# Two-layer encoder: gated feed-forward, windowed attention, depthwise convolution, output normalisation

A Trainium2 kernel in raw Bass, and a series of changes to it. Each change is traced through the code, then its result is given.

The activations stay in SBUF as `x`, eight chunks of 128 channels by 512 tokens, and each layer runs a feed-forward block, a mixing block with attention and convolution, and a second feed-forward block. Weight tiles pass through a ring of four slots: the sync engine loads `stage`, the scalar engine writes the high part `w_hi` (`hi_made`), the pool engine writes the remainder `w_lo` (`split`), and the tensor engine frees the slot (`used`). The gate, up and input products with the activations are triples of matmuls over high and low parts, `xs_hi` and `xs_lo`, whose chunks are counted by `x_hi_made` and `x_split`. Before the first layer a prologue scales `x` by `gain0` and forms the first `xs_hi` and `xs_lo`. All order between engines comes from semaphores that only count upwards, with most wait values computed from the layer `l` and a slot, turn or chunk number.

## The inputs

The reference program's inputs, by name, type and shape:

~~~text
x: float32 [1, 512, 1024]
ffn1_norm: float32 [2, 1024]
ffn1_w_gate: float32 [2, 1024, 2816]
ffn1_w_up: float32 [2, 1024, 2816]
ffn1_w_down: float32 [2, 2816, 1024]
mix_norm: float32 [2, 1024]
w_in: float32 [2, 1024, 1792]
conv_w: float32 [2, 31, 512]
conv_b: float32 [2, 512]
conv_ln_g: float32 [2, 512]
conv_ln_b: float32 [2, 512]
attn_sink: float32 [2, 8]
out_norm_conv: float32 [2, 512]
out_norm_attn: float32 [2, 512]
w_out: float32 [2, 1024, 1024]
ffn2_norm: float32 [2, 1024]
ffn2_w_gate: float32 [2, 1024, 2816]
ffn2_w_up: float32 [2, 1024, 2816]
ffn2_w_down: float32 [2, 2816, 1024]
final_norm: float32 [1024]
~~~

## The kernel

This version passes the check below. Parts that the changes do not touch are left out, as marked.

~~~python
import math
from contextlib import ExitStack
import numpy as np
import concourse.bass as bass
from concourse import mybir
P = 128
D_MODEL, SEQ, DEPTH, D_FF = 1024, 512, 2, 2816
D_CONV, CONV_WIDTH, HEAD_DIM = 512, 31, 64
N_Q_HEADS, N_KV_HEADS = 8, 2
GROUP = N_Q_HEADS // N_KV_HEADS
CONV_PAD = CONV_WIDTH // 2
EPS = 1e-6
MASKED = 1e30
ND = D_MODEL // P
NF = D_FF // P
NC = D_CONV // P
NB = SEQ // P
RING = 4
LINE = 64
BANKS = 4
DOWN = (6, 6, 5, 5)
assert sum(DOWN) == NF
IN_TILES = ["g0", "a0", "g1", "a1", "g2", "a2", "g3", "a3", "k", "q0", "q1", "q2", "q3", "v"]
IN_SLOTS = [(t,) for t in range(12)] + [(12, 0), (12, 1), (13, 0), (13, 1)]
IN_BANKS = [0, 1, 4, 5]
FIRST_BANKS = [4, 5, 6, 7, 1, 2, 3]
BY_VECTOR = 6
FFN_SLOTS, MIX_SLOTS = 2 * NF + 4 * ND, 24
LAYER_SLOTS = 2 * FFN_SLOTS + MIX_SLOTS
FFN_TURNS, MIX_TURNS = 2 * NF + ND, 24
LAYER_TURNS = 2 * FFN_TURNS + MIX_TURNS
OUT_A_TURN, OUT_C_TURN = 16, 24
SCALED = [t for t, name in enumerate(IN_TILES) if name[0] in "gkq"]
assert LAYER_SLOTS % RING == 0 and LAYER_TURNS % BANKS == 0
STATS = ["ffn1", "mix", "mean", "var", "attn", "conv", "ffn2"]
ROOTS = [s for s in STATS if s != "mean"]
BY_TOKEN = ["var", "attn", "conv"]
G_MIX, G_FFN2, G_NEXT = 0, 8, 16
CONV_W = 24
CONV_B = CONV_W + NC * CONV_WIDTH
LN_G, LN_B, G_CONV, G_ATTN = CONV_B + 4, CONV_B + 8, CONV_B + 12, CONV_B + 16
SINK = CONV_B + 20
N_PAR = SINK + N_Q_HEADS
ALU = mybir.AluOpType
ACT = mybir.ActivationFunctionType
# ... lines 46 to 48 left out
def keys_of(b):
    first = max(0, b - 1)
    return first, min(NB, b + 2) - first
def slope(kv, c):
    return 2.0 ** (-8.0 * (kv * GROUP + c + 1) / N_Q_HEADS)
FINAL_SPLIT = 5
FINAL_ORDER = list(range(FINAL_SPLIT, ND)) + list(range(FINAL_SPLIT))
PROBS = 3
N_GROUPS = 2 * NB
N_UNITS = N_GROUPS * GROUP
UNITS = [(g, c) for g in range(N_GROUPS) for c in range(GROUP)]
LEAD = 3 * GROUP
def attention_turns():
    turns = [("scores", *unit) for unit in UNITS[:LEAD]]
    for u, unit in enumerate(UNITS):
        turns.append(("turned", *unit))
        if u + LEAD < N_UNITS:
            turns.append(("scores", *UNITS[u + LEAD]))
    return {turn: n for n, turn in enumerate(turns)}
ATT = attention_turns()
ATT_BANK = [(6, 4, 5, 0)[k] if k < 4 else (6, 4, 5, 0)[k - 4] if k < 8 else (1, 6, 4, 5, 0)[(k - 8) % 5]
            for k in range(len(ATT))]
TURNS = list(ATT)
ATT_BEFORE = [next((TURNS[j] for j in range(k - 1, -1, -1) if ATT_BANK[j] == ATT_BANK[k]), None)
              for k in range(len(ATT))]
V_TAPS = 20
P_TAPS = CONV_WIDTH - V_TAPS
V_ORDER = ([(0, t) for t in range(8)]
# ... lines 77 to 80 left out
V_NO = {tap: n for n, tap in enumerate(V_ORDER)}
V_SPREAD = [0, 0, 4, 5, 6, 6, 6, 6, 5, 5, 5, 5, 3, 2]
P_SPREAD = [0, 0, 2, 3, 3, 3, 3, 3, 3, 3, 3, 2, 2, 2]
P_LATE = 12
LATE_TAPS = 20
assert len(V_NO) == NC * V_TAPS and sum(V_SPREAD) + 2 + LATE_TAPS == NC * V_TAPS
assert sum(P_SPREAD) + P_LATE == NC * P_TAPS
def encoder(nc, xT, first_gain, params, w_gu, w_down, w_in, w_out, out):
    with ExitStack() as ctx:
        def sb(name, shape, dt=F32, stack=ctx, align=32):
            return stack.enter_context(nc.sbuf_tensor(name, shape, dt, align_bytes=align))
        def sem(name):
            return ctx.enter_context(nc.semaphore(name))
# ... lines 94 to 145 left out
        LN_BANK = [6, 3, 6, 2]
        channel_sum = pool_taps
        gate_scale = odd_taps
        y_hi, y_lo = q_hi, q_lo
        with ExitStack() as region:
            result = sb("result", [P, ND, SEQ], F32, region)
            dist_int = sb("dist_int", [P, 3 * P], I32, region)
            dist_neg = sb("dist_neg", [P, 3 * P], F32, region)
        x_squares = result
        bank = [ctx.enter_context(nc.psum_tensor(f"bank{i}", [P, SEQ], F32)) for i in range(8)]
        side_bank = bank[7]
        conv_bank = [bank[2], bank[3]]
        landed = [sem(f"landed{i}") for i in range(RING)]
        gain_landed = sem("gain_landed")
        x_gained = sem("x_gained")
        x_high = sem("x_high")
        table_loaded = sem("table_loaded")
        x_landed = [sem(f"x_landed{i}") for i in range(4)]
        par_landed = sem("par_landed")
        hi_made = sem("hi_made")
        split = sem("split")
        used = sem("used")
        half_used = sem("half_used")
        evicted = sem("evicted")
        silu_made = sem("silu_made")
        h_made = sem("h_made")
        h_hi_made = sem("h_hi_made")
        h_split = sem("h_split")
        x_made = sem("x_made")
        x_half = sem("x_half")
        x_hi_made = sem("x_hi_made")
# ... lines 177 to 226 left out
        def slot_no(l, n):
            return l * LAYER_SLOTS + n
        def turn_no(l, n):
            return l * LAYER_TURNS + n
        def stat_no(l, name):
            return l * len(STATS) + STATS.index(name)
        def root_no(l, name):
            return l * len(ROOTS) + ROOTS.index(name)
        def spread_no(l, name):
            return l * len(BY_TOKEN) + BY_TOKEN.index(name)
        def scaled_no(l, t):
            return l * len(SCALED) + SCALED.index(t)
        def prep_no(l, which):
            return l * 3 + which
        def chunk(t, m):
            return t[:, m, :] if isinstance(m, int) else t[:, bass.ds(m, 1), :].rearrange("p o n -> p (o n)")
        def column(t, m):
            return t[:, m:m + 1] if isinstance(m, int) else t[:, bass.ds(m, 1)]
        FFNS = [(0, 0, 0, 0, "ffn1"), (FFN_SLOTS + MIX_SLOTS, FFN_TURNS + MIX_TURNS, NF, 2, "ffn2")]
        MIX_S, MIX_T = FFN_SLOTS, FFN_TURNS
        stat_bank = {"ffn1": side_bank, "mix": side_bank, "ffn2": side_bank, "attn": side_bank, "mean": bank[3], "var": bank[2], "conv": bank[3]}
        def gained_bank(m):
            return bank[FIRST_BANKS[m % len(FIRST_BANKS)]]
        def in_bank(t):
            return bank[IN_BANKS[t % BANKS]]
        def att_bank(turn, g, c):
            return bank[ATT_BANK[ATT[turn, g, c]]]
        V_SLOT = BANKS - 1
        block = ctx.enter_context(nc.Block())
        @block.sync
        def _(sp):
            def load(l, n, r, src, width):
                sp.wait_ge(split, slot_no(l, n) + 1)
                sp.dma_start(stage[:, r, 0:width], src).then_inc(landed[r], 16)
            def ffn_loads(l, which, base):
                with sp.Fori(0, 2 * NF // RING) as i:
                    for j in range(RING):
                        src = w_gu[bass.ds(l, 1), which, bass.ds(i * RING + j, 1)]
                        load(l, base + i * RING + j, j, src.rearrange("o t p n -> p (o t n)"), 8 * P)
                if which == 0:
                    sp.wait_ge(x_split, prep_no(l, 0) * ND + ND)
                    sp.dma_start(par[:], params[bass.ds(l, 1)].rearrange("o p n -> p (o n)")).then_inc(par_landed, 16)
                with sp.Fori(0, ND) as m:
# ... lines 270 to 294 left out
        def _(pool):
            pool.sem_inc(split, 1)
            nc.gpsimd.iota(dist_int[:], pattern=[[-1, 3 * P]], base=P, channel_multiplier=1).then_inc(consts_p, 1)
            nc.gpsimd.memset(ident[:], 0.0).then_inc(consts_p, 1)
            pool.wait_ge(consts_p, 2)
            nc.gpsimd.affine_select(out=ident[:], in_=ident[:], compare_op=ALU.not_equal, fill=1.0, base=0,
                                    pattern=[[-1, P]], channel_multiplier=1).then_inc(consts_p, 1)
            pool.wait_ge(consts_v, 3)
            nc.gpsimd.affine_select(out=dist[:], in_=dist[:], compare_op=ALU.is_ge, fill=MASKED, base=0,
                                    pattern=[[1, 3 * P]], channel_multiplier=-1).then_inc(consts_p, 1)
            pool.wait_ge(consts_p, 4)
            nc.gpsimd.affine_select(out=dist[:], in_=dist[:], compare_op=ALU.is_ge, fill=MASKED, base=2 * P,
                                    pattern=[[-1, 3 * P]], channel_multiplier=1).then_inc(consts_p, 1)
            def low(l, n, r):
                pool.wait_ge(hi_made, slot_no(l, n) + 1)
                nc.gpsimd.tensor_tensor(w_lo[:, r, :], stage[:, r, :], w_hi[:, r, :].bitcast(F32),
                                        ALU.subtract).then_inc(split, 1)
            def add_square(prep, m, first=False, of=sq):
                pool.wait_ge(squared, prep * ND + m + 1)
                if not first:
                    pool.wait_ge(sq_added, prep * ND + m)
                start = zero[:, 0:1].to_broadcast([P, SEQ])
                nc.gpsimd.tensor_tensor(sq_sum[:], start if first else sq_sum[:], of[:],
                                        ALU.add).then_inc(sq_added, 1)
            def ffn_steps(l, base, next_prep, last):
                with pool.Fori(0, NF // 2) as i:
                    for j in range(4):
                        low(l, base + i * 4 + j + RING, j)
                at = base + 2 * NF
                for j in range(4):
                    low(l, at + RING + j, j)
                add_square(next_prep, 0, first=True)
                with pool.Fori(1, ND - 1) as m:
                    for j in range(4):
                        low(l, at + m * 4 + RING + j, j)
                    add_square(next_prep, m)
                if not last:
                    for j in range(4):
                        low(l, at + ND * 4 + j, j)
                    add_square(next_prep, ND - 1)
            pool.wait_ge(small_made, 1)
            pool.wait_ge(x_landed[2], 16)
            pool.sem_inc(split, RING - 1)
            with pool.Fori(0, DEPTH) as l:
                for j in range(RING):
                    low(l, j, j)
                add_square(prep_no(l, 0), ND - 1)
                ffn_steps(l, 0, prep_no(l, 1), last=False)
                def mix_low(s):
                    low(l, MIX_S + s + RING, s % RING)
                def add_products(first, count):
                    for n in range(first, first + count):
                        c, t = divmod(n, P_TAPS)
                        if t == 0:
                            continue
                        add = n - c - 1
                        if t > 1:
                            pool.wait_ge(tap_added, l * NC * (P_TAPS - 1) + add)
                        pool.wait_ge(tap_product, l * NC * P_TAPS + n + 1)
                        nc.gpsimd.tensor_tensor(y_conv[:, c, :], y_conv[:, c, :], product[add % 3][:],
                                                ALU.add).then_inc(tap_added, 1)
                def diagonals(g):
                    pool.wait_ge(r_den_made, l * N_GROUPS + g + 1)
                    for c in range(GROUP):
                        if g:
                            pool.wait_ge(turned, l * N_UNITS + (g - 1) * GROUP + c + 1)
                        nc.gpsimd.tensor_tensor(diag[:, c, :], ident[:],
                                                r_den[:, g % PROBS, c:c + 1].to_broadcast([P, P]),
                                                ALU.mult).then_inc(diag_made, 1)
                def add_channel(c):
                    pool.wait_ge(taps_merged, l * NC + c + 1)
                    if c > 1:
                        pool.wait_ge(channels_added, l * (NC - 1) + c - 1)
                    nc.gpsimd.tensor_tensor(channel_sum[:], y_conv[:, 0, :] if c == 1 else channel_sum[:],
                                            y_conv[:, c, :], ALU.add).then_inc(channels_added, 1)
                def add_channel_squares():
                    for c in range(1, NC):
                        pool.wait_ge(y_squared, l * 3 * NC + c + 1)
                        if c > 1:
                            pool.wait_ge(squares_added, l * (NC - 1) + c - 1)
                        nc.gpsimd.tensor_tensor(channel_squares[0], channel_squares[0], channel_squares[c],
                                                ALU.add).then_inc(squares_added, 1)
                def add_result_squares(n):
                    for c in range(1, NC):
                        pool.wait_ge(y_squared, (l * 3 + 1 + n) * NC + c + 1)
                        if c > 1:
                            pool.wait_ge(result_added, (l * 2 + n) * (NC - 1) + c - 1)
                        of = channel_squares if n else [squares[:, i, :] for i in range(NC)]
                        nc.gpsimd.tensor_tensor(of[0], of[0], of[c], ALU.add).then_inc(result_added, 1)
# ... lines 384 to 407 left out
                for s in range(4):
# ... lines 409 to 411 left out
                    for m in (2 * s, 2 * s + 1):
                        pool.wait_ge(evicted, turn_no(l, MIX_T + OUT_A_TURN + m) + 1 + BANKS)
                        nc.gpsimd.tensor_tensor(x[:, m, :], x[:, m, :], work[:, m % BANKS, :],
                                                ALU.add).then_inc(x_half, 1)
# ... lines 416 to 420 left out
            add_square(prep_no(DEPTH, 0), ND - 1)
            pool.wait_ge(rstd_copied, 2 * DEPTH + 1)
            for m in range(FINAL_SPLIT, ND):
                pool.wait_ge(gained, FINAL_ORDER.index(m) + 1)
                nc.gpsimd.tensor_tensor(result[:, m, :], result[:, m, :], rstd[:], ALU.mult).then_inc(result_p, 1)
        @block.scalar
        def _(act):
            def high(l, n, r, uses):
                act.wait_ge(landed[r], uses * 16 + 16)
                act.wait_ge(used, slot_no(l, n) + 1)
                nc.scalar.activation(w_hi[:, r, :], stage[:, r, :], ACT.Copy).then_inc(hi_made, 1)
            def uses_of(l, n, r):
                return l * (LAYER_SLOTS // RING) + n
            def root(l, name, by_token=False):
                act.wait_ge(stat_made, stat_no(l, name) + 1)
                act.wait_ge(rstd_made, root_no(l, name) + 1)
                to, source = (std_token[:], stat_bank[name][:, 0:NB]) if by_token else (std[:], stat_bank[name][:])
                count = D_CONV if name in ("attn", "var", "conv") else D_MODEL
                nc.scalar.activation(to, source, ACT.Sqrt, bias=eps[:], scale=1.0 / count).then_inc(std_made, 1)
            def ffn_steps(l, base, turns, name, last):
                root(l, name)
                with act.Fori(0, NF // 2) as i:
                    for j in range(2):
                        f = i * 2 + j
                        high(l, base + f * 2 + RING, 2 * j, uses_of(l, base // RING + 1 + i, 0))
                        act.wait_ge(evicted, turn_no(l, turns + f * 2) + 1 + BANKS)
                        nc.scalar.activation(work[:, 2 * j, :], work[:, 2 * j, :], ACT.Silu).then_inc(silu_made, 1)
                        high(l, base + f * 2 + 1 + RING, 2 * j + 1, uses_of(l, base // RING + 1 + i, 0))
                at = base + 2 * NF
                def down(m):
                    for j in range(4):
                        high(l, at + m * 4 + RING + j, j, uses_of(l, at // RING + 1 + m, 0))
                with act.Fori(0, ND - 1) as m:
                    down(m)
                if not last:
                    down(ND - 1)
            act.dma_start(gain0[:], first_gain).then_inc(gain_landed, 16)
            for i in range(4):
                act.dma_start(x[:, 2 * i:2 * i + 2, :],
                              xT.rearrange("(k p) n -> p k n", p=P)[:, 2 * i:2 * i + 2, :]).then_inc(x_landed[i], 16)
            act.wait_ge(small_made, 1)
            nc.scalar.activation(std_token[:, 0:1], zero[:], ACT.Copy).then_inc(table_loaded, 1)
            act.wait_ge(gain_landed, 16)
            for m in range(ND):
                if m % 2 == 0:
                    act.wait_ge(x_landed[m // 2], 16)
                if m >= len(FIRST_BANKS):
                    act.wait_ge(x_split, m - len(FIRST_BANKS) + 1)
                nc.scalar.activation(gained_bank(m)[:], x[:, m, :], ACT.Copy,
                                     scale=gain0[:, m:m + 1]).then_inc(x_gained, 1)
                if m >= BY_VECTOR:
                    act.wait_ge(x_gained, m + 1)
                    nc.scalar.activation(xs_hi[:, m, :], gained_bank(m)[:], ACT.Copy).then_inc(x_high, 1)
                if m == 1:
                    high(0, 0, 0, 0)
                elif m == 5:
                    high(0, 1, 1, 0)
            for l in range(DEPTH):
                for j in range(0 if l else 2, RING):
                    high(l, j, j, uses_of(l, 0, 0))
                ffn_steps(l, 0, 0, "ffn1", last=False)
                def mix_high(s):
                    high(l, MIX_S + s + RING, s % RING, uses_of(l, (MIX_S + s) // RING + 1, 0))
                def tile_ready(t):
                    act.wait_ge(evicted, turn_no(l, MIX_T + t) + 1 + BANKS)
                def scaled_ready(t):
                    act.wait_ge(scaled, scaled_no(l, t) + 1)
                def gate_tanh(t):
                    scaled_ready(t)
                    nc.scalar.activation(in_bank(t)[:], in_bank(t)[:], ACT.Tanh, scale=0.5).then_inc(tanh_made, 1)
                def high_qk(t, hi):
                    scaled_ready(t)
                    nc.scalar.activation(hi, in_bank(t)[:], ACT.Copy).then_inc(qk_hi, 1)
                def exp_scores(g, c):
                    b, kv = divmod(g, 2)
                    n = keys_of(b)[1] * P
                    unit = probs[g % PROBS][:, c, 0:n]
                    act.wait_ge(scores_taken, l * N_UNITS + g * GROUP + c + 1)
                    nc.scalar.activation(unit, unit, ACT.Exp, bias=neg_max[:, g % PROBS, c:c + 1], scale=-1.0,
                                         accum_out=p_sum[:, g % PROBS, c:c + 1]).then_inc(exped, 1)
                def exp_sink(g):
                    act.wait_ge(sink_ready, l * N_GROUPS + g + 1)
                    nc.scalar.activation(sink_exp[:, g % PROBS, :], sink_arg[:, g % PROBS, :], ACT.Exp).then_inc(sink_exped, 1)
                def evict_o(g):
                    b, kv = divmod(g, 2)
                    rows = slice(HEAD_DIM * kv, HEAD_DIM * (kv + 1))
                    act.wait_ge(o_made, l * N_GROUPS + g + 1)
                    nc.scalar.activation(y_attn[rows, :, b * P:(b + 1) * P],
                                         side_bank[rows, :].rearrange("p (c q) -> p c q", q=P),
                                         ACT.Copy).then_inc(o_evicted, 1)
                def products(first, count):
                    for n in range(first, first + count):
                        c, t = divmod(n, P_TAPS)
# ... lines 514 to 519 left out
                        nc.scalar.activation(to, glu[:, c, V_TAPS + t:V_TAPS + t + SEQ], ACT.Copy,
                                             scale=par[:, at:at + 1]).then_inc(tap_product, 1)
                def keep_turned(g, c):
                    n = keys_of(g // 2)[1]
                    act.wait_ge(turned, l * N_UNITS + g * GROUP + c + 1)
                    if g >= 2 and c == 0:
                        act.wait_ge(o_made, l * N_GROUPS + g - 1)
                    src = att_bank("turned", g, c)[:, 0:n * P].rearrange("p (k q) -> p k q", q=P)
                    nc.scalar.activation(pt[:, g % 2, 0:n, c, :], src, ACT.Copy).then_inc(pt_made, 1)
                root(l, "mix")
                done = 0
# ... lines 531 to 559 left out
                def square_channels(c):
                    act.wait_ge(centred, l * NC + c + 1)
                    nc.scalar.activation(channel_squares[c], y_conv[:, c, :], ACT.Square).then_inc(y_squared, 1)
                def high_attention(c):
                    nc.scalar.activation(xs_hi[:, c, :], y_attn[:, c, :], ACT.Copy,
                                         scale=par[:, G_ATTN + c:G_ATTN + c + 1]).then_inc(y_hi_made, 1)
# ... lines 566 to 599 left out
                def square_results(c):
                    nc.scalar.activation(glu[:, c, CONV_PAD:CONV_PAD + SEQ], bank[LN_BANK[c]][:],
                                         ACT.Square).then_inc(y_squared, 1)
# ... lines 603 to 627 left out
        def _(dve):
# ... lines 629 to 644 left out
            def split_x(prep, m, gain, gain_at):
                dve.wait_ge(x_hi_made, prep * ND + m + 1)
                nc.vector.scalar_tensor_tensor(chunk(xs_lo, m), chunk(x, m), column(gain, gain_at + m),
                                               chunk(xs_hi, m).bitcast(F32), ALU.mult,
                                               ALU.subtract).then_inc(x_split, 1)
            def recip(l, name):
                dve.wait_ge(std_made, root_no(l, name) + 1)
                nc.vector.reciprocal(rstd[:], std[:]).then_inc(rstd_made, 1)
            def rstd_ready(l, name):
                dve.wait_ge(rstd_made, root_no(l, name) + 2)
            def token_recip(l, name):
                dve.wait_ge(std_made, root_no(l, name) + 1)
                nc.vector.reciprocal(rstd_token[:, int(name != "var"), :], std_token[:]).then_inc(rstd_made, 1)
            def take_rstd(copy, spread_value, name):
                dve.wait_ge(spread, spread_value)
                nc.vector.tensor_copy(rstd[:], stat_bank[name][:]).then_inc(rstd_copied, 1)
                dve.wait_ge(rstd_copied, copy + 1)
            def tile_summed(l, slot):
                dve.wait_ge(used, slot_no(l, slot) + 1 + RING)
            def scale_tile(b, w, inc=1):
                nc.vector.tensor_tensor(work[:, w, :], bank[b][:], rstd[:], ALU.mult).then_inc(evicted, inc)
            def own(l, turn):
                dve.wait_ge(evicted, turn_no(l, turn) + 1 + BANKS)
            def ffn_steps(l, base, turns, h_base, prep, name, gain_at):
                recip(l, name)
                with dve.Fori(0, NF // 2) as i:
                    rstd_ready(l, name)
                    for j in range(2):
                        f = i * 2 + j
                        h_no = l * 2 * NF + h_base + f
                        for part in (2 * j, 2 * j + 1):
                            tile_summed(l, base + i * 4 + part)
                            scale_tile(part, part)
                        own(l, turns + f * 2 + 1)
                        dve.wait_ge(silu_made, h_no + 1)
                        nc.vector.tensor_tensor(work[:, 2 * j + 1, :], work[:, 2 * j, :], work[:, 2 * j + 1, :],
                                                ALU.mult).then_inc(h_made, 1)
                        dve.wait_ge(h_made, h_no + 1)
                        nc.vector.tensor_scalar(chunk(h_hi, f), work[:, 2 * j + 1, :], 1.0, None,
                                                ALU.mult).then_inc(h_hi_made, 1)
                        dve.wait_ge(h_hi_made, h_no + 1)
                        nc.vector.tensor_tensor(chunk(h_lo, f), work[:, 2 * j + 1, :], chunk(h_hi, f).bitcast(F32),
                                                ALU.subtract).then_inc(h_split, 1)
                with dve.Fori(0, ND // 4) as i:
                    dve.wait_ge(par_landed, l * 16 + 16)
                    for j in range(4):
                        m = i * 4 + j
                        tile_summed(l, base + 2 * NF + m * 4 + 3)
                        nc.vector.scalar_tensor_tensor(chunk(x, m), bank[j][:], 0.5, chunk(x, m), ALU.mult,
                                                       ALU.add).then_inc(evicted, 1)
                        own(l, turns + 2 * NF + m)
                        dve.wait_ge(sq_added, prep * ND + m)
                        nc.vector.tensor_tensor(sq[:], chunk(x, m), chunk(x, m), ALU.mult).then_inc(squared, 1)
                        high_x(m, par, gain_at)
                        split_x(prep, m, par, gain_at)
            def high_x(m, gain, gain_at):
                nc.vector.tensor_scalar(chunk(xs_hi, m), chunk(x, m), column(gain, gain_at + m), None,
                                        ALU.mult).then_inc(x_hi_made, 1)
            for m in range(ND):
                if m < BY_VECTOR:
                    dve.wait_ge(x_gained, m + 1)
                    nc.vector.tensor_copy(xs_hi[:, m, :], gained_bank(m)[:]).then_inc(x_hi_made, 1)
                    dve.wait_ge(x_hi_made, m + 1)
                else:
                    dve.wait_ge(x_high, m - BY_VECTOR + 1)
                nc.vector.tensor_tensor(xs_lo[:, m, :], gained_bank(m)[:], xs_hi[:, m, :].bitcast(F32),
                                        ALU.subtract).then_inc(x_split, 1)
            dve.sem_inc(x_hi_made, ND - BY_VECTOR)
            for m in range(ND):
                to = x_squares[:, m, :] if m < ND - 1 else sq[:]
                nc.vector.tensor_tensor(to, x[:, m, :], x[:, m, :], ALU.mult).then_inc(squared, 1)
            for m in range(1, ND - 1):
                dve.wait_ge(squared, m + 1)
                if m > 1:
                    dve.wait_ge(sq_added, m)
                nc.vector.tensor_tensor(sq_sum[:], x_squares[:, 0, :] if m == 1 else sq_sum[:], x_squares[:, m, :],
                                        ALU.add).then_inc(sq_added, 2 if m == 1 else 1)
            with dve.Fori(0, DEPTH) as l:
                ffn_steps(l, 0, 0, 0, prep_no(l, 1), "ffn1", G_MIX)
                def turn(t):
                    return MIX_T + t
                def in_summed(t):
                    tile_summed(l, MIX_S + (t if t < 12 else 13 + 2 * (t - 12)))
                def out_summed(slot, m):
                    if m % 2:
                        tile_summed(l, MIX_S + slot + m // 2)
                    else:
                        dve.wait_ge(half_used, l * ND + (slot - 16) + m // 2 + 1)
                def own_tile(t):
                    own(l, turn(t))
# ... lines 735 to 743 left out
                def open_gate(t):
                    dve.wait_ge(tanh_made, l * NC + t // 2 + 1)
                    nc.vector.scalar_tensor_tensor(gate_scale[:], in_bank(t)[:], 1.0, rstd[:], ALU.add,
                                                   ALU.mult).then_inc(evicted, 1)
                def gated(t):
                    in_summed(t)
                    own_tile(t - 1)
                    nc.vector.scalar_tensor_tensor(glu[:, t // 2, CONV_PAD:CONV_PAD + SEQ], in_bank(t)[:], 0.5,
                                                   gate_scale[:], ALU.mult, ALU.mult).then_inc(evicted, 1)
                def low_qk(t, n, hi, lo):
                    dve.wait_ge(qk_hi, l * (NC + 1) + n + 1)
                    nc.vector.tensor_tensor(lo, in_bank(t)[:], hi.bitcast(F32), ALU.subtract).then_inc(evicted, 1)
                def taps(first, count):
                    for n in range(first, first + count):
                        c, t = V_ORDER[n]
# ... lines 759 to 771 left out
                def merge(c):
                    dve.wait_ge(tapped, l * NC * V_TAPS + V_NO[c, V_TAPS - 1] + 1)
                    dve.wait_ge(tap_added, (l * NC + c + 1) * (P_TAPS - 1))
                    nc.vector.tensor_tensor(y_conv[:, c, :], y_conv[:, c, :], conv_bank[c % 2][:],
                                            ALU.add).then_inc(taps_merged, 1)
# ... lines 777 to 793 left out
                def sink_args(g):
                    kv = g % 2
                    dve.wait_ge(scores_taken, l * N_UNITS + (g + 1) * GROUP)
                    nc.vector.tensor_tensor(sink_arg[:, g % PROBS, :], neg_max[:, g % PROBS, :],
                                            par[:, SINK + kv * GROUP:SINK + (kv + 1) * GROUP],
                                            ALU.add).then_inc(sink_ready, 1)
# ... lines 800 to 852 left out
                def centre(c):
                    nc.vector.scalar_tensor_tensor(y_conv[:, c, :], stat_bank["mean"][:], -1.0 / D_CONV,
                                                   y_conv[:, c, :], ALU.mult, ALU.add).then_inc(centred, 1)
# ... lines 856 to 877 left out
                def out_a(m):
                    if m >= BANKS:
                        dve.wait_ge(x_half, l * ND + m - BANKS + 1)
                    out_summed(16, m)
                    nc.vector.tensor_tensor(work[:, m % BANKS, :], in_bank(m)[:], rstd[:],
                                            ALU.mult).then_inc(evicted, 1)
                def split_attention(c):
                    dve.wait_ge(y_hi_made, l * 2 * NC + c + 1)
                    nc.vector.scalar_tensor_tensor(xs_lo[:, c, :], y_attn[:, c, :], par[:, G_ATTN + c:G_ATTN + c + 1],
                                                   xs_hi[:, c, :].bitcast(F32), ALU.mult,
                                                   ALU.subtract).then_inc(y_split, 1)
                def scale_channels(c):
                    dve.wait_ge(y_squared, l * 3 * NC + c + 1)
                    nc.vector.tensor_tensor(y_conv[:, c, :], y_conv[:, c, :], stat_bank["var"][:],
                                            ALU.mult).then_inc(ln_scaled, 1)
# ... lines 893 to 922 left out
                def split_new_x(m):
                    dve.wait_ge(x_hi_made, prep_no(l, 2) * ND + m + 1)
                    nc.vector.scalar_tensor_tensor(xs_lo[:, m, :], in_bank(m)[:], par[:, G_FFN2 + m:G_FFN2 + m + 1],
                                                   xs_hi[:, m, :].bitcast(F32), ALU.mult,
                                                   ALU.subtract).then_inc(x_split, 1)
# ... lines 928 to 947 left out
        def _(pe):
            pe.sem_inc(used, RING)
            def triple(to, wh, wl, mh, ml, first, last):
                nc.tensor.matmul(to, wh, mh, start=first, stop=False)
                nc.tensor.matmul(to, wh, ml, start=False, stop=False)
                return nc.tensor.matmul(to, wl, mh, start=False, stop=last)
            def weights(r, i):
                at = slice(i * P, (i + 1) * P)
                return w_hi[:, r, at], w_lo[:, r, at]
            def take(l, n):
                pe.wait_ge(split, slot_no(l, n) + 1 + RING)
            def open_bank(l, turn):
                pe.wait_ge(evicted, turn_no(l, turn) + 1)
            def statistic(name, of):
                nc.tensor.matmul(stat_bank[name][:], ones[:], of, start=True, stop=True).then_inc(stat_made, 1)
            def x_statistic(l, name):
                pe.wait_ge(sq_added, l * 3 * ND + {"ffn1": ND, "mix": 2 * ND, "ffn2": 3 * ND}[name])
                statistic(name, sq_sum[:])
            def sum_tokens(to, of):
                for b in range(NB):
                    last = nc.tensor.matmul(to[:, b:b + 1], of[:, b * P:(b + 1) * P], ones[:, 0:1],
                                            start=True, stop=True)
                last.then_inc(stat_made, 1)
            def spread_factors(l, name):
                pe.wait_ge(rstd_made, root_no(l, name) + 2)
                to, factors = stat_bank[name], rstd_token[:, int(name != "var"), :]
                for b in range(NB):
                    last = nc.tensor.matmul(to[:, b * P:(b + 1) * P], factors[:, b:b + 1].to_broadcast([P, P]),
                                            ident[:], start=True, stop=True)
                last.then_inc(spread, 1)
            def model_tile(l, n, r, turn, b, prep=None, part=(0, ND), between=None):
                first, end = part
                take(l, n)
                if first == 0:
                    open_bank(l, turn)
                for k in range(first, end):
                    if prep is not None:
                        pe.wait_ge(x_split, prep * ND + k + 1)
                    last = triple(bank[b][:], *weights(r, k - first), xs_hi[:, k, :], xs_lo[:, k, :], k == 0,
                                  k == ND - 1)
                    if k == end - 1:
                        last.then_inc(used, 1)
                    if between and k in between:
                        between[k]()
            def first_tile(turn):
                open_bank(0, turn)
                pe.wait_ge(hi_made, 1)
                for k in range(ND):
                    wh = weights(0, k)[0]
                    pe.wait_ge(x_split, k + 1)
                    nc.tensor.matmul(bank[0][:], wh, xs_hi[:, k, :], start=k == 0, stop=False)
                    nc.tensor.matmul(bank[0][:], wh, xs_lo[:, k, :], start=False, stop=False)
                take(0, 0)
                for k in range(ND):
                    last = nc.tensor.matmul(bank[0][:], weights(0, k)[1], xs_hi[:, k, :], start=False, stop=k == ND - 1)
                last.then_inc(used, 1)
            def ffn_steps(l, base, turns, h_base, prep, name):
                first = l == 0 and name == "ffn1"
                if first:
                    first_tile(turns)
                for j in range(int(first), 4):
                    model_tile(l, base + j, j, turns + j, j, prep if j == 0 else None,
                               between={3: lambda: x_statistic(l, name)} if j == 2 else None)
                with pe.Fori(1, NF // 2) as i:
                    for j in range(4):
                        model_tile(l, base + i * 4 + j, j, turns + i * 4 + j, j)
                with pe.Fori(0, ND // 4) as i:
                    for j in range(4):
                        turn = turns + 2 * NF + i * 4 + j
                        open_bank(l, turn)
                        f = 0
                        for s, count in enumerate(DOWN):
                            take(l, base + 2 * NF + (i * 4 + j) * 4 + s)
                            pe.wait_ge(h_split, l * 2 * NF + h_base + f + count)
                            for k in range(count):
                                last = triple(bank[j][:], *weights(s, k), h_hi[:, f, :], h_lo[:, f, :], f == 0,
                                              f == NF - 1)
                                f += 1
                            last.then_inc(used, 1)
            pe.wait_ge(consts_v, 1)
            pe.wait_ge(consts_p, 3)
            for l in range(DEPTH):
                ffn_steps(l, 0, 0, 0, prep_no(l, 0), "ffn1")
                def in_tile(t, between=None):
                    model_tile(l, MIX_S + t, t % RING, MIX_T + t, IN_BANKS[t % BANKS], prep_no(l, 1) if t == 0 else None,
                               between=between)
                def half_tile(t, half):
                    s = 12 + 2 * (t - 12) + half
                    model_tile(l, MIX_S + s, s % RING, MIX_T + t, IN_BANKS[t % BANKS], part=(4 * half, 4 * half + 4))
                def tile_taken(t):
                    pe.wait_ge(evicted, turn_no(l, MIX_T + t) + 1 + BANKS)
                def bank_taken(k):
                    if ATT_BEFORE[k] is None:
                        tile_taken({6: 9, 4: 10, 5: 11, 0: 12, 1: 13}[ATT_BANK[k]])
                    elif ATT_BEFORE[k][0] == "scores":
                        pe.wait_ge(scores_taken, l * N_UNITS + UNITS.index(ATT_BEFORE[k][1:]) + 1)
                    else:
                        pe.wait_ge(pt_made, l * N_UNITS + UNITS.index(ATT_BEFORE[k][1:]) + 1)
# ... lines 1046 to 1058 left out
                def turn_weights(g, c):
# ... lines 1060 to 1064 left out
                    for i in range(n):
                        last = nc.tensor.matmul(att_bank("turned", g, c)[:, i * P:(i + 1) * P],
                                                probs[g % PROBS][:, c, i * P:(i + 1) * P], diag[:, c, :],
                                                start=True, stop=True)
                    last.then_inc(turned, 1)
                def weigh_values(g):
                    first, n = keys_of(g // 2)
# ... lines 1072 to 1074 left out
                    for i in range(n):
                        last = nc.tensor.matmul(side_bank[:], v[:, first + i, :],
                                                pt[:, g % 2, i, :, :].rearrange("p c q -> p (c q)"), start=i == 0,
                                                stop=i == n - 1)
                    last.then_inc(o_made, 1)
                def out_tiles(first_slot, first_turn, hi, lo, done, between):
                    for m in range(ND):
# ... lines 1082 to 1107 left out
                def channel_mean():
                    pe.wait_ge(channels_added, (l + 1) * (NC - 1))
                    statistic("mean", channel_sum[:])
                def channel_variance():
                    pe.wait_ge(squares_added, (l + 1) * (NC - 1))
                    sum_tokens(stat_bank["var"], channel_squares[0])
                def attention_statistic():
                    pe.wait_ge(result_added, (l * 2 + 1) * (NC - 1))
                    sum_tokens(stat_bank["attn"], squares[:, 0, :])
                def conv_statistic():
                    pe.wait_ge(result_added, (l + 1) * 2 * (NC - 1))
                    sum_tokens(stat_bank["conv"], channel_squares[0])
# ... lines 1120 to 1164 left out
def by_partition(v):
    return v.reshape(v.shape[0], -1, P).transpose(0, 2, 1)
def tiles_of(w, n_out):
    *lead, k, n = w.shape
    w = w.reshape(*lead, k // P, P, n // n_out, n_out)
    d = len(lead)
    w = w.transpose(*range(d), d + 2, d + 1, d, d + 3)
    return w.reshape(*lead, n // n_out, P, k // P * n_out)
def heads_paired(v, axis):
    shape = v.shape
    v = v.reshape(*shape[:axis], N_KV_HEADS, GROUP, HEAD_DIM, *shape[axis + 1:])
    return v.swapaxes(axis, axis + 1).reshape(shape)
def kernel(**inputs):
# ... lines 1178 to 1189 left out
    def gate_up(ffn):
        both = np.stack([tiles_of(a[f"{ffn}_w_gate"], P), tiles_of(a[f"{ffn}_w_up"], P)], axis=2)
        return both.reshape(DEPTH, 2 * NF, P, 8 * P)
# ... lines 1193 to 1213 left out
    args = [nc.dram_tensor(k, v.shape, mybir.dt.from_np(v.dtype), kind="ExternalInput").ap()
            for k, v in arrays.items()]
    out = nc.dram_tensor("out", (D_MODEL, SEQ), F32, kind="ExternalOutput").ap()
# ... lines 1217 to 1220 left out
~~~

## The check

Each version is built for the chip and then run in the instruction-level simulator with its race detector on. The run must end, and the outputs must be finite and agree with the reference within bounds. A version can fail by a data race (a PSUM bank conflict among them), a semaphore race, a deadlock, NaN or inf, wrong values, a read of memory that it has not written, or a refusal by the build. The simulator fills memory that was never written with NaN and refuses most reads of bytes that still belong to an earlier tile.

## Change 1, to the kernel above

~~~diff
--- before.py
+++ after.py
@@ -989,23 +989,8 @@
                         last.then_inc(used, 1)
                     if between and k in between:
                         between[k]()
-            def first_tile(turn):
-                open_bank(0, turn)
-                pe.wait_ge(hi_made, 1)
-                for k in range(ND):
-                    wh = weights(0, k)[0]
-                    pe.wait_ge(x_split, k + 1)
-                    nc.tensor.matmul(bank[0][:], wh, xs_hi[:, k, :], start=k == 0, stop=False)
-                    nc.tensor.matmul(bank[0][:], wh, xs_lo[:, k, :], start=False, stop=False)
-                take(0, 0)
-                for k in range(ND):
-                    last = nc.tensor.matmul(bank[0][:], weights(0, k)[1], xs_hi[:, k, :], start=False, stop=k == ND - 1)
-                last.then_inc(used, 1)
             def ffn_steps(l, base, turns, h_base, prep, name):
-                first = l == 0 and name == "ffn1"
-                if first:
-                    first_tile(turns)
-                for j in range(int(first), 4):
+                for j in range(4):
                     model_tile(l, base + j, j, turns + j, j, prep if j == 0 else None,
                                between={3: lambda: x_statistic(l, name)} if j == 2 else None)
                 with pe.Fori(1, NF // 2) as i:
@@ -1026,7 +1011,7 @@
                             last.then_inc(used, 1)
             pe.wait_ge(consts_v, 1)
             pe.wait_ge(consts_p, 3)
-            for l in range(DEPTH):
+            with pe.Fori(0, DEPTH) as l:
                 ffn_steps(l, 0, 0, 0, prep_no(l, 0), "ffn1")
                 def in_tile(t, between=None):
                     model_tile(l, MIX_S + t, t % RING, MIX_T + t, IN_BANKS[t % BANKS], prep_no(l, 1) if t == 0 else None,
~~~

The tensor engine's separate `first_tile` is removed, so the first gate tile goes through `model_tile` like the others, and its layer loop becomes a `pe.Fori`. Two things are to be checked: whether the `split` and `x_split` waits in `model_tile` order every read of `w_hi`, `w_lo`, `xs_hi` and `xs_lo` after its write, and whether every wait value holds with `l` as a loop register.

`high(0, 0, 0, 0)` writes slot 0 of `w_hi` and adds 1 to `hi_made`; `low(0, 0, 0)` waits for that 1, writes `w_lo` and adds 1 to `split`. The pool engine seeds `split` with 1 + 3 = 4, and `take(0, 0)` waits for 0 + 1 + 4 = 5. So tile 0 starts after both parts exist. With `prep` 0 it waits `x_split` >= k + 1 for each k, and the vector engine adds that from the write of `xs_lo`, issued after `x_hi_made` or `x_high` covered `xs_hi`. Tiles 1 to 3 stand behind the wait for 8, which also ends the reads of gained banks 1, 2, 3 and 7.

The printed wait values use `l` only in products and sums: `l * LAYER_SLOTS` is 176 l, `l * LAYER_TURNS` is 128 l, and `prep * ND` is 24 l plus a constant. A feed-forward block adds 44 + 32 = 76 to `used`, which is `FFN_SLOTS`. Both strides divide by 4, so ring slots and banks stay static. The Python test `first = l == 0 and name == "ffn1"` is gone, and tile 0 still adds 1 to `used`.

Verdict: it passes the check.

Result: the version passed the check.

## Change 2, on top of change 1

~~~diff
--- before.py
+++ after.py
@@ -23,8 +23,8 @@
 IN_TILES = ["g0", "a0", "g1", "a1", "g2", "a2", "g3", "a3", "k", "q0", "q1", "q2", "q3", "v"]
 IN_SLOTS = [(t,) for t in range(12)] + [(12, 0), (12, 1), (13, 0), (13, 1)]
 IN_BANKS = [0, 1, 4, 5]
-FIRST_BANKS = [4, 5, 6, 7, 1, 2, 3]
-BY_VECTOR = 6
+FIRST_BANKS = [4, 5, 6]
+BY_VECTOR = 4
 FFN_SLOTS, MIX_SLOTS = 2 * NF + 4 * ND, 24
 LAYER_SLOTS = 2 * FFN_SLOTS + MIX_SLOTS
 FFN_TURNS, MIX_TURNS = 2 * NF + ND, 24
@@ -158,7 +158,6 @@
         landed = [sem(f"landed{i}") for i in range(RING)]
         gain_landed = sem("gain_landed")
         x_gained = sem("x_gained")
-        x_high = sem("x_high")
         table_loaded = sem("table_loaded")
         x_landed = [sem(f"x_landed{i}") for i in range(4)]
         par_landed = sem("par_landed")
@@ -333,7 +332,7 @@
                         low(l, at + ND * 4 + j, j)
                     add_square(next_prep, ND - 1)
             pool.wait_ge(small_made, 1)
-            pool.wait_ge(x_landed[2], 16)
+            pool.wait_ge(x_landed[0], 16)
             pool.sem_inc(split, RING - 1)
             with pool.Fori(0, DEPTH) as l:
                 for j in range(RING):
@@ -470,13 +469,12 @@
                                      scale=gain0[:, m:m + 1]).then_inc(x_gained, 1)
                 if m >= BY_VECTOR:
                     act.wait_ge(x_gained, m + 1)
-                    nc.scalar.activation(xs_hi[:, m, :], gained_bank(m)[:], ACT.Copy).then_inc(x_high, 1)
+                    nc.scalar.activation(xs_hi[:, m, :], gained_bank(m)[:], ACT.Copy).then_inc(x_hi_made, 1)
                 if m == 1:
-                    high(0, 0, 0, 0)
-                elif m == 5:
-                    high(0, 1, 1, 0)
-            for l in range(DEPTH):
-                for j in range(0 if l else 2, RING):
+                    act.wait_ge(landed[0], 16)
+                    nc.scalar.activation(w_hi[:, 0, :], stage[:, 0, :], ACT.Copy).then_inc(hi_made, 1)
+            with act.Fori(0, DEPTH) as l:
+                for j in range(RING):
                     high(l, j, j, uses_of(l, 0, 0))
                 ffn_steps(l, 0, 0, "ffn1", last=False)
                 def mix_high(s):
@@ -704,12 +702,9 @@
                 if m < BY_VECTOR:
                     dve.wait_ge(x_gained, m + 1)
                     nc.vector.tensor_copy(xs_hi[:, m, :], gained_bank(m)[:]).then_inc(x_hi_made, 1)
-                    dve.wait_ge(x_hi_made, m + 1)
-                else:
-                    dve.wait_ge(x_high, m - BY_VECTOR + 1)
+                dve.wait_ge(x_hi_made, m + 1)
                 nc.vector.tensor_tensor(xs_lo[:, m, :], gained_bank(m)[:], xs_hi[:, m, :].bitcast(F32),
                                         ALU.subtract).then_inc(x_split, 1)
-            dve.sem_inc(x_hi_made, ND - BY_VECTOR)
             for m in range(ND):
                 to = x_squares[:, m, :] if m < ND - 1 else sq[:]
                 nc.vector.tensor_tensor(to, x[:, m, :], x[:, m, :], ALU.mult).then_inc(squared, 1)
~~~

The prologue uses three gained banks, moves the scalar engine's `xs_hi` signals from `x_high` to `x_hi_made`, writes out slot 0's high part, and loops layers with `act.Fori` over all `RING` slots. Two things are to be checked: whether each `x_hi_made` value the vector engine awaits proves that chunk of `xs_hi` written, and whether `hi_made` counts each weight slot exactly once.

For m from 0 to 3 the vector engine copies `xs_hi[:, m, :]` and adds 1 to `x_hi_made`; from 4 on the scalar engine adds to the same semaphore. At m = 4 the scalar engine waits `x_split` >= 4 - 3 + 1 = 2 and its own `x_gained` >= 5. `x_split` reaches 2 with the vector engine's subtraction for m = 1, when `x_hi_made` is 2. The vector engine then issues its copy for m = 2 and waits for 3. The scalar engine's +1 for chunk 4 can supply that 3 while chunk 2 is still being written. The Trainium skill's VectorE page says that engine's DRAIN does not make a read after write on it safe, and this wait no longer proves the write.

Slot 0 of `w_hi` is written at m == 1 and again by `high(l, j, j, uses_of(l, 0, 0))` at l = 0, j = 0. That makes `hi_made` 2 with slot 1 unwritten, and `low(0, 1, 1)` waits for just 2. This second fault comes later: the scalar queue is strict FIFO, and the loop stands behind the m = 4 increment.

Verdict: it fails with a semaphore race.

Result: the version failed with a semaphore race.

~~~text
SemaphoreRace: Activation (I-1558) increments semaphore 123:x_hi_made from 4 to 5 and is not ordered after DVE (I-2748)'s wait for it >= 3, which can be met by DVE (I-2746) (incremented it to 3) and also by this update: on hardware the wait may pass after either.
~~~

## Change 3, on top of change 1

~~~diff
--- before.py
+++ after.py
@@ -23,8 +23,8 @@
 IN_TILES = ["g0", "a0", "g1", "a1", "g2", "a2", "g3", "a3", "k", "q0", "q1", "q2", "q3", "v"]
 IN_SLOTS = [(t,) for t in range(12)] + [(12, 0), (12, 1), (13, 0), (13, 1)]
 IN_BANKS = [0, 1, 4, 5]
-FIRST_BANKS = [4, 5, 6, 7, 1, 2, 3]
-BY_VECTOR = 6
+FIRST_BANKS = [4, 5, 6]
+BY_VECTOR = 4
 FFN_SLOTS, MIX_SLOTS = 2 * NF + 4 * ND, 24
 LAYER_SLOTS = 2 * FFN_SLOTS + MIX_SLOTS
 FFN_TURNS, MIX_TURNS = 2 * NF + ND, 24
@@ -333,7 +333,7 @@
                         low(l, at + ND * 4 + j, j)
                     add_square(next_prep, ND - 1)
             pool.wait_ge(small_made, 1)
-            pool.wait_ge(x_landed[2], 16)
+            pool.wait_ge(x_landed[0], 16)
             pool.sem_inc(split, RING - 1)
             with pool.Fori(0, DEPTH) as l:
                 for j in range(RING):
@@ -470,13 +470,12 @@
                                      scale=gain0[:, m:m + 1]).then_inc(x_gained, 1)
                 if m >= BY_VECTOR:
                     act.wait_ge(x_gained, m + 1)
-                    nc.scalar.activation(xs_hi[:, m, :], gained_bank(m)[:], ACT.Copy).then_inc(x_high, 1)
+                    nc.scalar.activation(xs_hi[:, m, :], gained_bank(m)[:], ACT.Copy).then_inc(x_hi_made, 1)
                 if m == 1:
-                    high(0, 0, 0, 0)
-                elif m == 5:
-                    high(0, 1, 1, 0)
-            for l in range(DEPTH):
-                for j in range(0 if l else 2, RING):
+                    act.wait_ge(landed[0], 16)
+                    nc.scalar.activation(w_hi[:, 0, :], stage[:, 0, :], ACT.Copy).then_inc(hi_made, 1)
+            with act.Fori(0, DEPTH) as l:
+                for j in range(RING):
                     high(l, j, j, uses_of(l, 0, 0))
                 ffn_steps(l, 0, 0, "ffn1", last=False)
                 def mix_high(s):
@@ -704,12 +703,9 @@
                 if m < BY_VECTOR:
                     dve.wait_ge(x_gained, m + 1)
                     nc.vector.tensor_copy(xs_hi[:, m, :], gained_bank(m)[:]).then_inc(x_hi_made, 1)
-                    dve.wait_ge(x_hi_made, m + 1)
-                else:
-                    dve.wait_ge(x_high, m - BY_VECTOR + 1)
+                dve.wait_ge(x_hi_made, m + 1)
                 nc.vector.tensor_tensor(xs_lo[:, m, :], gained_bank(m)[:], xs_hi[:, m, :].bitcast(F32),
                                         ALU.subtract).then_inc(x_split, 1)
-            dve.sem_inc(x_hi_made, ND - BY_VECTOR)
             for m in range(ND):
                 to = x_squares[:, m, :] if m < ND - 1 else sq[:]
                 nc.vector.tensor_tensor(to, x[:, m, :], x[:, m, :], ALU.mult).then_inc(squared, 1)
~~~

The gained banks drop to three, scalar-made `xs_hi` chunks signal `x_hi_made` while `x_high` stays declared, and slot 0's early high copy precedes an `act.Fori` covering all `RING` slots. Two things are to be checked: whether `hi_made` stays equal to the number of distinct `w_hi` slots written, and whether the vector engine's `x_hi_made` waits identify the chunk it reads whichever engine increments first.

At m == 1 the scalar engine copies `stage[:, 0, :]` into `w_hi[:, 0, :]` and adds 1 to `hi_made`. The loop `for j in range(RING)` at l = 0 begins with `high(0, 0, 0, ...)`, whose waits `landed[0]` >= 16 and `used` >= 1 are already met. It writes slot 0 again and brings `hi_made` to 2 with one distinct slot written. `low(0, 1, 1)` waits for exactly 2, so it can read `w_hi[:, 1, :]` before any write. The count stays one ahead from there.

`x_hi_made` gets +1 from the vector engine for m = 0 to 3 and from the scalar engine for m = 4 to 7; `x_high` is declared but idle. At m = 4 the scalar engine waits `x_split` >= 2, reached by the vector engine's subtraction for m = 1. It is then free to add its +1 to a count of 2 while the vector engine's copy of chunk 2 is in flight. The wait `dve.wait_ge(x_hi_made, m + 1)` for 3 passes on either increment, and `xs_hi[:, 2, :]` may be unwritten. The strict-FIFO scalar queue holds this increment ahead of the loop, so this semaphore race is met before the slot fault.

Verdict: it fails with a semaphore race.

Result: the version failed with a semaphore race.

~~~text
SemaphoreRace: Activation (I-1558) increments semaphore 124:x_hi_made from 4 to 5 and is not ordered after DVE (I-2748)'s wait for it >= 3, which can be met by DVE (I-2746) (incremented it to 3) and also by this update: on hardware the wait may pass after either.
~~~
